# A change to a kernel

A Trainium2 kernel in Tile. Each change is traced through the code before it is run; then its result is given, and at the end why.

## The inputs

From the reference program:

~~~python
D_MODEL = 1024
BATCH = 1
SEQ = 1024
DEPTH = 1
CHUNK = 64
D_SHORT = D_MODEL
D_CONF = D_MODEL
SHORT_K = 3
CONF_K = 31
D_FF = -(-8 * D_MODEL // (3 * 256)) * 256
N_MOD = 6
EPS = 1e-6
LN_EPS = 1e-5
SPLITS = (D_SHORT, 2 * D_SHORT, 3 * D_SHORT,
          3 * D_SHORT + D_CONF, 3 * D_SHORT + 2 * D_CONF,
          3 * D_SHORT + 2 * D_CONF + D_MODEL)
D_IN = 3 * D_SHORT + 2 * D_CONF + 2 * D_MODEL
kernel_name = 'hybrid_shortconv_conformer_gated_block'
_drawn_inputs = setup_inputs
def setup_inputs(seed: int = 0) -> dict:
    key = jax.random.key(seed)
    ks = jax.random.split(key, 20)
    n = jax.random.normal
    d = D_MODEL
    return {
        'x': n(ks[0], (BATCH, SEQ, d), jnp.float32),
        'c': n(ks[1], (BATCH, d), jnp.float32),
        'w_ada': n(ks[2], (DEPTH, d, N_MOD * d), jnp.float32) * (0.5 * d ** -0.5),
        'b_ada': n(ks[3], (DEPTH, N_MOD * d), jnp.float32) * 0.02,
        'norm_mix_g': 1.0 + 0.05 * n(ks[4], (DEPTH, d), jnp.float32),
        'w_in': n(ks[5], (DEPTH, d, D_IN), jnp.float32) * d ** -0.5,
        'conv_short_w': n(ks[6], (DEPTH, SHORT_K, D_SHORT), jnp.float32) * SHORT_K ** -0.5,
        'w_short_out': n(ks[7], (DEPTH, D_SHORT, d), jnp.float32) * D_SHORT ** -0.5,
        'conv_conf_w': n(ks[8], (DEPTH, CONF_K, D_CONF), jnp.float32) * CONF_K ** -0.5,
        'conv_conf_b': n(ks[9], (DEPTH, D_CONF), jnp.float32) * 0.02,
        'conf_ln_g': 1.0 + 0.05 * n(ks[10], (DEPTH, D_CONF), jnp.float32),
        'conf_ln_b': n(ks[11], (DEPTH, D_CONF), jnp.float32) * 0.02,
        'w_conf_out': n(ks[12], (DEPTH, D_CONF, d), jnp.float32) * D_CONF ** -0.5,
        'w_o': n(ks[13], (DEPTH, d, d), jnp.float32) * d ** -0.5,
        'norm_ffn_g': 1.0 + 0.05 * n(ks[14], (DEPTH, d), jnp.float32),
        'w_ffn_in': n(ks[15], (DEPTH, d, 2 * D_FF), jnp.float32) * d ** -0.5,
        'w_ffn_out': n(ks[16], (DEPTH, D_FF, d), jnp.float32) * D_FF ** -0.5,
        'final_norm_g': 1.0 + 0.05 * n(ks[17], (d,), jnp.float32),
    }
def setup_inputs(seed=0):
    import zlib
    import numpy as np
    out = dict(_drawn_inputs(seed))
    spreads = {}
    factors = {'norm_mix_g': 3.012,
     'conv_conf_b': 25.169,
     'conf_ln_g': 46.514,
     'conf_ln_b': 64.0,
     'norm_ffn_g': 4.231}
    for name, (base, spread) in spreads.items():
        noise = np.random.default_rng([zlib.crc32(name.encode()), seed]).standard_normal(out[name].shape)
        drawn = base * np.exp(spread * noise) if base else spread * noise
        out[name] = __import__('jax').numpy.asarray(drawn.astype(out[name].dtype))
    for name, factor in factors.items():
        out[name] = (out[name] * factor).astype(out[name].dtype)
    return out
~~~

## The kernel

This version passes the check below. Parts that the changes do not touch are left out, as marked.

~~~python
from contextlib import ExitStack, contextmanager
import numpy as np
import concourse.bass as bass
import concourse.tile as tile
from concourse import mybir
from concourse._compat import with_exitstack
F32 = mybir.dt.float32
F32R = mybir.dt.float32r
AF = mybir.ActivationFunctionType
ALU = mybir.AluOpType
P = 128
D = 1024
T = 1024
H = 512
KC = D // P
DFF = 2816
FC = DFF // P
SK = 3
CK = 31
EPS = 1e-6
LN_EPS = 1e-5
V_GMIX, V_GFFN, V_GFIN, V_LNG, V_LNB, V_CB = (8 * i for i in range(6))
V_SW = 48
V_CW = V_SW + SK * KC
V_ADA = V_CW + CK * KC
NV = V_ADA + 48
ADA_ORDER = [b for k in range(KC) for b in (8 + k, k)] + list(range(16, 48))
LEAD = 7
WHOLE = 3
CLOCK = (7, 2, 6, 10)
KEPT = 3
SECOND = [*range(KC - KEPT, KC), *range(KC - KEPT)]
SQ_LAST = 2
X1_AT = 5
AHEAD = 2
PAIRS = [
# ... lines 37 to 41 left out
CONV_DUALS = 11.5
NORM_AT = 1
LAG = 2
APART = 3
POOL_LAST = (0, 3, 5)
PRODUCTS = "1265734"
GROUP, GROUPS = 3, 3
REST = 2 * GROUP * GROUPS
PIECES = [(0, 512), (512, 256), (768, 256)]
FILL = 248
@with_exitstack
def block_kernel(ctx: ExitStack, tc: tile.TileContext, x0, xT, c, vecs, ada, w_first, w_plain, w_duals,
                 w_short, w_conf, w_o, w_fi, w_fo, w_last, outT):
    nc = tc.nc
    def pool(name, bufs, **kw):
        return ctx.enter_context(tc.tile_pool(name=name, bufs=bufs, **kw))
    def open_pool(name, bufs, stack=None, **kw):
        p = tc.tile_pool(name=name, bufs=bufs, reuse_waits="tile", **kw)
        return p, (stack.enter_context(p) if stack else p.__enter__())
    def close(*pools):
        for p, _ in reversed(pools):
            p.__exit__(None, None, None)
# ... lines 64 to 76 left out
    def ps_tile(name):
        return psp.tile([P, H], F32, tag="ps", name=name)
    def ps2_tile(name):
        return ps2p.tile([P, H], F32, tag="ps2", name=name)
    def hl_tile(name, dt=F32R):
        return tp.tile([P, H], dt, tag="t", name=name)
    def s_tile(name, dt=F32):
        return hl_tile(name, dt)
    def g_tile(name):
        return gsp.tile([P, H], F32, tag="gs", name=name)
    def f32(t):
        return t.bitcast(F32)
    halves = (slice(0, H), slice(H, T))
    nc.gpsimd.memset(fill.tile([P, FILL], F32, name="fill"), 0.0)
    vec = cp.tile([P, NV], F32, name="vec")
    cs = cp.tile([P, D], F32, name="cs")
    ones = cp.tile([P, P], F32, name="ones")
    nc.vector.memset(ones, 1.0)
    eps1 = cp.tile([P, 1], F32, name="eps1")
    nc.vector.memset(eps1, EPS)
    eps2 = cp.tile([P, 1], F32, name="eps2")
    nc.vector.memset(eps2, LN_EPS)
    mod = cp.tile([P, 48], F32, name="mod")
    naff1 = cp.tile([P, KC], F32, name="naff1")
    aff2 = cp.tile([P, KC], F32, name="aff2")
    ng = cp.tile([P, V_LNG], F32, name="ng")
    wsum = cp.tile([P, CK // 2 * KC], F32, name="wsum")
    def col(base, k):
        return vec[:, base + k : base + k + 1]
    def modc(i):
        return mod[:, i : i + 1]
    raws = [rawp] * 3 + [rawbp] * 2
    def raw_tile(n=1024):
        raws.append(raws.pop(0))
        return raws[-1].tile([P, 1024], F32, tag="raw", name="raw")[:, :n]
    def load(src, n=1024):
        raw = raw_tile(n)
        nc.sync.dma_start(raw, src)
        return raw
    pool_los = []
    def weights(src, n=1024, after=(), lo_engine=nc.vector):
        return split_w(load(src, n), n, after, lo_engine)
    def split_w(raw, n, after=(), lo_engine=nc.vector):
        wh = whp.tile([P, 1024], F32R, tag="wh", name="wh")[:, :n]
        wl = wlp.tile([P, 1024], F32R, tag="wl", name="wl")[:, :n]
        with ExitStack() as order:
            for ins in after:
                order.enter_context(tc.issue_after(ins))
            hi = nc.scalar.copy(wh, raw)
            lo = lo_engine.tensor_tensor(wl, raw, f32(wh), ALU.subtract)
        split_w.hi, split_w.lo = hi.ins, lo.ins
        if n == T and lo_engine is nc.gpsimd:
            pool_los.append((hi.ins, lo.ins))
        return wh, wl
    def dual_units(mats, n, early=0, eng=nc.vector):
        a = {}
        def get(*blocks):
            for b in blocks:
                a[b] = load(mats[("11", "12", "21", "22").index(b)], n)
        def sums(which):
            if "1" in which:
                a["s1"] = a["22"] if early == 2 else raw_tile(n)
                eng.tensor_tensor(a["s1"], a["21"], a["22"], ALU.add)
            if "3" in which:
                eng.tensor_tensor(a["21"], a["21"], a["11"], ALU.add)
            if "2" in which:
                dual_units.ins = eng.tensor_tensor(a["11"], a["11"], a["s1"], ALU.add).ins
        def unit(m):
            if early == 2:
                get(*{"1": ("11",), "2": ("12",), "6": ("21", "22", "11"), "3": ("12",), "4": ("22",)}.get(m, ()))
            elif early:
                get(*{"1": ("11",), "2": ("12", "21", "22", "11")}.get(m, ()))
            elif m == "1":
                get("11", "12", "21", "22")
            if m in "12":
                w = split_w(a["1" + m], n, (), eng)
                if eng is nc.gpsimd:
                    sums("13" if m == "1" else "2")
                return w
            if m == "6" and eng is not nc.gpsimd:
                sums("132")
            if m == "3":
                eng.tensor_tensor(a["12"], a["12"], a["11"], ALU.add)
            return split_w(a[{"6": "11", "5": "s1", "7": "21", "3": "12", "4": "22"}[m]], n, (), eng)
        return {m: (lambda m=m: unit(m)) for m in PRODUCTS}
    plan = [None] * KC
    plan += [(w_plain[0], 1024)]
    for d in range(len(PAIRS) // 2):
        units = dual_units([w_duals[d, m] for m in range(4)], 1024, eng=nc.gpsimd)
        plan += [units[m] for m in PRODUCTS]
    plan += [(w_short[k], 1024, (), nc.gpsimd) for k in range(KC)]
    plan += [(w[k], 1024) for w in (w_conf, w_o) for ks in (range(KC), SECOND[KEPT:]) for k in ks]
    ready = []
    def next_w(ahead=AHEAD):
        fetch(ahead + 1)
        return ready.pop(0)
    def fetch(n):
        while plan and len(ready) < n:
            unit = plan.pop(0)
            ready.append(unit() if callable(unit) else weights(*unit))
    def modulation(i, raw=None):
        if raw is None:
            raw = load(ada[i])
        else:
            nc.sync.dma_start(raw, ada[i])
        modulation_of(i, raw)
    def modulation_of(i, raw):
        b = ADA_ORDER[i]
        nc.vector.tensor_tensor_reduce(
            out=raw, in0=raw, in1=cs, scale=1.0, scalar=col(V_ADA, b),
            op0=ALU.mult, op1=ALU.add, accum_out=modc(b),
        )
    def affine(dst, k, sc, gains, g):
        nc.vector.scalar_tensor_tensor(
            out=dst[:, k : k + 1], in0=modc(sc + k), scalar=1.0, in1=gains[:, g + k : g + k + 1],
            op0=ALU.add, op1=ALU.mult,
        )
    def mm3(outs, wsl, w, xs, first, last, again=False):
        if w[1] is None:
            for ps, x in zip(outs, xs):
                mm3.ins = nc.tensor.matmul(ps, w[0][:, wsl], x, start=first, stop=last).ins
            return
        wh, wl = w[0][:, wsl], w[1][:, wsl]
        for ps, (xh, xl) in zip(outs, xs):
            nc.tensor.matmul(ps, wh, xh, start=first, stop=False, skip_group_check=again)
            nc.tensor.matmul(ps, wh, xl, start=False, stop=False, skip_group_check=again)
        for ps, (xh, _) in zip(outs, xs):
            mm3.ins = nc.tensor.matmul(ps, wl, xh, start=False, stop=last, skip_group_check=again).ins
    def col_block(w, act, hs, name):
        outs = [ps_tile(f"{name}{h}") for h in hs]
        for k in range(KC):
            mm3(outs, slice(k * P, k * P + P), w, [act[k][h] for h in hs], k == 0, k == KC - 1)
        return outs
    def product(banks, m, t, evac=None, between=None, y_tile=ps2_tile, z_tile=ps_tile, onto=""):
        w = next_w()
        b = {"1": "x", "6": "x", "7": "x", "4": "x", "2": "y", "5": "z", "3": "z"}[m]
        n = len(t)
        for p in range(2):
            if (b, p) not in banks:
                banks[b, p] = {"x": ps_tile, "y": y_tile, "z": z_tile}[b](b)
            ps = banks[b, p]
            for k in range(n):
                c0 = (p * n + k) * P
                mm3([ps], slice(c0, c0 + P), w, [t[k]], m in "125" and m not in onto and k == 0, k == n - 1, m in "6734" + onto)
            if evac:
                evac(p, m, ps)
            if between and p == 0:
                between()
    def split(src, tile_of, name):
        hi, lo = tile_of(name + "h", dt=F32R), tile_of(name + "l", dt=F32R)
        nc.scalar.copy(hi, src)
        split.ins = nc.vector.tensor_tensor(lo, src, f32(hi), ALU.subtract).ins
        return hi, lo
    def t_pair(name):
        return hl_tile(name + "h"), hl_tile(name + "l")
    def t_split(src, hi, lo):
        t_split.act = nc.scalar.copy(hi, src).ins
        t_split.ins = nc.vector.tensor_tensor(lo, src, f32(hi), ALU.subtract).ins
    def minus(out, a, b):
        nc.vector.scalar_tensor_tensor(out=out, in0=a, scalar=-1.0, in1=b, op0=ALU.mult, op1=ALU.subtract)
    def rstd_start(ss, eps, name, n=H, tile_of=g_tile):
        r, t = tile_of(name + "r")[:, :n], tile_of(name + "t")[:, :n]
        ss = ss[:, :n]
        act = nc.scalar.activation(r, ss, AF.Abs_reciprocal_sqrt, bias=eps)
        return ss, eps, r, t, act.ins
    def rstd_end(ss, eps, r, t, exp):
        nc.vector.scalar_tensor_tensor(out=t, in0=r, scalar=-0.5, in1=r, op0=ALU.mult, op1=ALU.mult)
        nc.vector.scalar_tensor_tensor(out=t, in0=ss, scalar=eps, in1=t, op0=ALU.add, op1=ALU.mult)
        nc.vector.scalar_tensor_tensor(out=r, in0=t, scalar=1.5, in1=r, op0=ALU.add, op1=ALU.mult)
        return r
    def rstd_square(begun):
        ss, eps, r, q, _ = begun
        nc.scalar.activation(q, r, AF.Square, scale=0.5 ** 0.5)
        return ss, r, q
    def rstd_negative(ss, r, q):
        nc.vector.scalar_tensor_tensor(out=q, in0=ss, scalar=EPS, in1=q, op0=ALU.add, op1=ALU.mult)
        nc.vector.scalar_tensor_tensor(out=r, in0=q, scalar=1.5, in1=r, op0=ALU.subtract, op1=ALU.mult)
        return r
    def load_rsqrt(ins):
        with tc.issue_after(ins):
            nc.scalar.activation(cp.tile([P, 1], F32, name="rs"), ones[:, :1], AF.Abs_reciprocal_sqrt)
    def modulate(src, r, scale, shift, name, begun=None):
        begin = nc.vector.scalar_tensor_tensor(
            out=src, in0=src if begun is None else begun, scalar=scale, in1=r, op0=ALU.mult, op1=ALU.mult
# ... lines 261 to 265 left out
        hi, lo = hl_tile(name + "h"), hl_tile(name + "l")
# ... lines 267 to 270 left out
        nc.scalar.activation(src, src, AF.Identity, bias=shift)
        modulate.ins = begin.ins, act.ins, last.ins
        return hi, lo
    kept = []
    def first_w(k):
        w = next_w(min(AHEAD, KC - 1 - k))
        if k >= KC - KEPT:
            kept.append(w)
        return w
    def second_w(i):
        if i < KEPT:
            fetch(i)
            return kept.pop(0)
        return next_w()
    def first_operands(act, n=2):
        return [(second_w(i), act(i)) for i in range(n)]
    def row_blocks(act, n, name, ops, unit, joined=2):
        outs = [(ps_tile if o < 6 else ps2_tile)(f"{name}{o}") for o in range(n)]
        ops = list(ops)
# ... lines 290 to 300 left out
    x = {}
    def squares_x(src, acc=None, clock=0):
        for t in src:
            sq = g_tile("sq")
            act = nc.scalar.activation(sq, t, AF.Square, scale=1.0 / 32.0)
            if acc is None:
                acc = sq
            else:
                add = nc.vector.tensor_tensor(acc, acc, sq, ALU.add)
                if clock:
                    keep_clock(keep_clock.ins, clock, sq)
        squares_x.ins = act.ins, add.ins
        return acc
    def norm_start(acc, name, n=H, tile_of=g_tile, ss_tile=ps_tile):
        ss = ss_tile("ss")
        acc = acc if isinstance(acc, list) else [acc]
        for t in acc:
            norm_start.ins = nc.tensor.matmul(ss[:, :n], ones, t, start=t is acc[0], stop=t is acc[-1]).ins
        return rstd_start(ss, eps1, name, n, tile_of)
    u = []
    gate_dram = {(b, j): dram.tile([P, T], F32, name=f"gate_{b}{j}") for b in "ab" for j in range(KC)}
    def uc_tile(name, n=T + CK - 1, dt=F32):
        return ucp.tile([P, T + CK - 1], dt, tag="uc", name=name)[:, :n]
    def u_tile(j):
        t = uc_tile(f"u{j}")
        nc.vector.memset(t[:, : CK - 1], 0.0)
        return t
    def glu(j, h, gl, vc):
        if h == 0:
            u.append(u_tile(j))
        sig = g_tile("sig")
        nc.scalar.activation(sig, gl, AF.Sigmoid)
        nc.vector.tensor_tensor(u[j][:, CK - 1 + h * H : CK - 1 + (h + 1) * H], vc, sig, ALU.mult)
    def gate(b, j, h, ps):
        sig = g_tile("sig")
        nc.scalar.activation(sig, ps, AF.Sigmoid)
        nc.scalar.dma_start(gate_dram[b, j][:, halves[h]], sig)
    def keep_clock(ins, n, src=None):
        t = ps2_tile("clock")[:, :P]
        src = ones if src is None else src[:, :P]
        for _ in range(n):
            with tc.issue_after(ins) if ins else ExitStack():
                ins = nc.tensor.matmul(t, ones, src, start=True, stop=True).ins
        keep_clock.ins = ins
    hT = [[None, None] for _ in range(KC)]
    crow = diffp.tile([P, T + CK - 1], F32, tag="diff", name="diff")[:1, :D]
# ... lines 347 to 349 left out
    nc.scalar.activation(cp.tile([P, 1], F32, name="si"), ones[:, :1], AF.Silu)
# ... lines 351 to 363 left out
    keep_clock.ins = mm.ins
# ... lines 365 to 374 left out
    def lead_w(k):
        if k < WHOLE:
            return load(w_first[k], LEAD * P), None
        w = weights(w_first[k], LEAD * P, modulate.ins[:1])
        if k >= KC - KEPT:
            kept.append(w)
        return w
    def act_x(k, h):
        nonlocal rx_0, rx_1
        if h == 0:
            with ExitStack() as after:
                after.enter_context(tc.issue_after(modulate.ins[0] if k else squares_x.ins[1]))
                for i in range(2 * k, 2 * k + 2):
                    modulation(i, ucp.tile([P, T + CK - 1], F32, tag="uc", name="ada")[:, :D])
# ... lines 389 to 413 left out
    def again_w(i):
        if i < KEPT:
            fetch(i // 2)
            return kept.pop(0)
        return next_w(1 if i < KC - 2 else AHEAD)
# ... lines 419 to 428 left out
    KH = KC // 2
# ... lines 430 to 432 left out
        (b11, b12), (b21, b22) = ((x[i, 0], x[i, 1]) for i in (k, k + KH))
# ... lines 434 to 441 left out
    for h, ps in enumerate(col_block(next_w(), hT, (0, 1), "gb")):
# ... lines 443 to 448 left out
    q_dram = {}
    def q_store(j):
        q_dram[j] = dram.tile([P, T], F32, name=f"q{j}")
        nc.sync.dma_start(q_dram[j], sc[j])
    def short_conv(j, p, banks):
        sc[j] = uc_tile(f"sc{j}", T)
        for h, ps in enumerate(banks):
            nc.scalar.activation(ps, p[:, h * H : (h + 1) * H], AF.Copy, scale=col(V_SW, j))
        for h, ps in enumerate(banks):
            for s in range(1, SK):
                nc.vector.scalar_tensor_tensor(
                    out=ps if s < SK - 1 else sc[j][:, halves[h]], in0=p[:, h * H + s : (h + 1) * H + s],
                    scalar=col(V_SW + s * KC, j), in1=ps, op0=ALU.mult, op1=ALU.add,
                )
    reads = [(0.0, t_split.ins)]
    def plus(out, ps, b):
        plus.ins = nc.vector.tensor_tensor(out, ps, b, ALU.add).ins
    def times(out, a, b):
        plus.ins = nc.vector.tensor_tensor(out, a, b, ALU.mult).ins
    def minus_times(out, a, b):
        plus.ins = nc.vector.scalar_tensor_tensor(out=out, in0=a, scalar=-1.0, in1=b, op0=ALU.mult, op1=ALU.mult).ins
    late = []
    def run_late(ins):
        with tc.issue_after(ins):
            while late:
                late.pop(0)()
    def win_evac(d, pairs, banks):
        st = [{} for _ in pairs]
        def start(e, kind, j):
# ... lines 478 to 487 left out
            else:
                e["b"] = [None, g_tile("v")]
        def evac(i, m, ps):
            plus.ins = None
            read(i, m, ps)
            if plus.ins:
                reads.append((d + (2 * PRODUCTS.index(m) + i + 1) / (2 * len(PRODUCTS)), plus.ins))
        def read(i, m, ps):
            kind, j, *rest = pairs[i]
            e = st[i]
            if m in "165":
                if m == "5":
                    e["z"] = e["c"][1] if kind == "g" else g_tile("z")
                copy = nc.scalar.copy({"1": banks["y", i], "6": e.get("b", [0, 0])[1], "5": e.get("z")}[m], ps)
                if i:
                    run_late(copy.ins)
            elif m == "2":
                start(e, kind, j)
                if kind == "q":
                    times(sc[j][:, halves[0]], ps, sc[j][:, halves[0]])
                elif kind == "g":
                    nc.scalar.activation(e["b"][0], ps, AF.Sigmoid)
                else:
                    nc.scalar.copy(e["b"][0], ps)
            elif m == "7":
                z = banks["y", i] if kind == "q" else e["z"]
                plus(z, ps, e["z"])
                if kind == "g":
                    late.append(lambda: nc.scalar.activation(z, z, AF.Sigmoid, scale=-1.0))
                elif kind == "q":
                    minus_times(sc[j + 1][:, halves[1]], z, sc[j + 1][:, halves[1]])
            elif m == "3":
                b, z = e["b"][1], e["z"]
                if kind == "u":
                    nc.scalar.activation(z, z, AF.Sigmoid, scale=-1.0)
                plus(b if kind == "g" else ps, ps, b)
                if kind == "u":
                    times(b, ps, z)
                elif kind == "p":
                    minus_times(b, ps, z)
                elif kind == "q":
                    times(sc[j][:, halves[1]], ps, sc[j][:, halves[1]])
                else:
                    late.append(lambda: nc.scalar.activation(b, b, AF.Sigmoid))
            elif kind == "u":
                nc.scalar.activation(ps, ps, AF.Sigmoid, scale=-1.0)
                times(e["b"][0], ps, e["b"][0])
            elif kind == "p":
                minus_times(e["b"][0], ps, e["b"][0])
                late.append(lambda: short_conv(j, e["p"], [banks["x", p] for p in range(2)]))
            elif kind == "q":
                minus_times(sc[j + 1][:, halves[0]], ps, sc[j + 1][:, halves[0]])
                for n in range(2):
                    q_store(j + n)
            else:
                nc.scalar.activation(e["c"][0], ps, AF.Sigmoid, scale=-1.0)
                late.append(lambda: [nc.scalar.dma_start(gate_dram[g], t) for g, t in zip((j, *rest), e["t"])])
        return evac
    qT = [[None, None] for _ in range(KC)]
    def q_load(j, h):
        qT[j][h] = t_pair(f"q{j}{h}")
        nc.sync.dma_start(f32(qT[j][h][1]), q_dram[j][:, halves[h]])
    def q_split(j, h):
        hi, q = qT[j][h]
        nc.scalar.copy(hi, f32(q))
        with tc.issue_after(reads[-1][1]):
            nc.vector.tensor_tensor(q, f32(q), f32(hi), ALU.subtract)
    taps = vec[:, V_CW : V_CW + CK // 2 * 2 * KC].rearrange("p (j two k) -> p j two k", two=2, k=KC)
    with tc.issue_after(modulate.ins[0]):
        nc.vector.tensor_tensor(wsum.rearrange("p (j k) -> p j k", k=KC), taps[:, :, 0], taps[:, :, 1], ALU.add)
    cv_dram = [dram.tile([P, T], F32, name=f"cv{j}") for j in range(KC)]
    NE = (T + CK - 1) // 2
    TAPS = CK // 2 * 3 + 2
    def read_at(t):
        return max((r for r in reads if r[0] <= t), key=lambda r: r[0])[1]
    def conv(j):
        eo = u[j].rearrange("p (n two) -> p n two", two=2)
        ev, od = eo[:, :, 0], eo[:, :, 1]
        diff = diffp.tile([P, T + CK - 1], F32, tag="diff", name="diff")
        d, e = diff[:, :NE], diff[:, NE : 2 * NE - 1]
        with tc.issue_after(read_at(j * CONV_DUALS / KC)):
            nc.vector.tensor_tensor(d, ev, od, ALU.subtract)
            nc.vector.tensor_tensor(e, ev[:, 1:], od[:, : NE - 1], ALU.subtract)
        a0, a1 = ps2_tile("c0"), ps2_tile("c1")
        n = 0
        def tap(out, src, s, wt, acc):
            nonlocal n
            n += 1
            with tc.issue_after(read_at((j * TAPS + n) * CONV_DUALS / (KC * TAPS))):
                tap.ins = nc.vector.scalar_tensor_tensor(
                    out=out, in0=src[:, s : s + H], scalar=wt, in1=acc, op0=ALU.mult, op1=ALU.add
                ).ins
        with tc.issue_after(read_at(j * CONV_DUALS / KC)):
            nc.vector.tensor_scalar(a0, od[:, :H], wsum[:, j : j + 1], col(V_CB, j), ALU.mult, ALU.add)
        for s in range(1, CK // 2 + 1):
            last = s == CK // 2
            tap(a0, od, s, col(V_CW + 2 * s * KC, j) if last else wsum[:, s * KC + j : s * KC + j + 1], a0)
        for s in range(CK // 2):
            tap(eo[:, :H, 1] if s == CK // 2 - 1 else a1, e, s, col(V_CW + (2 * s + 1) * KC, j), a1 if s else a0)
        for s in range(CK // 2 + 1):
            tap(eo[:, :H, 0] if s == CK // 2 else a0, d, s, col(V_CW + 2 * s * KC, j), a0)
    def add_conv(j):
        hi, lo = pool_los[min(int((j + 1) * CONV_DUALS * 7 / KC) + 5, 7 * n_duals + 1)]
        with tc.issue_after(hi):
            nc.scalar.dma_start(cv_dram[j], u[j][:, :T])
        with tc.issue_after(lo):
            for h in range(2):
                nc.gpsimd.tensor_tensor(tot[h], tot[h], u[j][:, halves[h]], ALU.add)
    cv = []
    tot = [hl_tile(f"tot{h}", dt=F32) for h in range(2)]
    for t in tot:
        nc.gpsimd.memset(t, 0.0)
    def ln_mean():
        mu = []
        for h in range(2):
            mps = ps_tile("mu")
            nc.tensor.matmul(mps, ones, tot[h], start=True, stop=True)
            nc.scalar.activation(tot[h], mps, AF.Copy, scale=1.0 / D)
            mu.append(tot[h])
        return mu
    sqs = [None, None]
    def ln_square(j):
        cv.append(uc_tile(f"cv{j}", T))
        nc.sync.dma_start(cv[j], cv_dram[j])
        for h in range(2):
            nc.vector.tensor_tensor(cv[j][:, halves[h]], cv[j][:, halves[h]], mu[h], ALU.subtract)
            sq = g_tile("sq")
            nc.scalar.activation(sq, cv[j][:, halves[h]], AF.Square, scale=1.0 / 32.0)
            if j == 0:
                sqs[h] = sq
            else:
                nc.vector.tensor_tensor(sqs[h], sqs[h], sq, ALU.add)
    def ln_rstd(sqs):
        rs = []
        for h in range(2):
            var = ps_tile("var")
            nc.tensor.matmul(var, ones, sqs[h], start=True, stop=True)
            rs.append(rstd_start(var, eps2, f"rl{h}"))
        return [rstd_end(*r) for r in rs]
    n_duals = len(PAIRS) // 2
    ring = [[ps_tile("bank") for _ in range(2)] for _ in "xyz"]
    for d in range(n_duals):
        banks = {(b, p): ring[(d + i) % 3][p] for i, b in enumerate("xyz") for p in range(2)}
        evac = win_evac(d, PAIRS[2 * d : 2 * d + 2], banks)
        for i, m in enumerate(PRODUCTS):
            product(banks, m, th[m], evac, onto="2")
            if d == n_duals - 1:
                for n in range(4 * i, min(4 * i + 4, 2 * KC)):
                    q_load(n // 2, n % 2)
                for n in range(4 * i - 8, 4 * i - 4):
                    if 0 <= n < 2 * KC:
                        q_split(n // 2, n % 2)
    while late:
        late.pop(0)()
    zs = {}
    def act_b(k, h):
        z = cv[k][:, halves[h]]
        with ExitStack() as order:
            if (KC - 1, 1) in ma:
                order.enter_context(tc.issue_after(ma["ins"]))
            nc.vector.tensor_tensor(z, z, rl[h], ALU.mult)
        nc.scalar.activation(z, z, AF.Silu, bias=col(V_LNB, k), scale=col(V_LNG, k))
        zs[k, h] = split(z, s_tile, "zs")
    order_b = [(k, 0) for k in range(KC)] + [(k, 1) for k in SECOND]
    def next_b(i):
        if i + 1 < 2 * KC:
            act_b(*order_b[i + 1])
        loaded.append((24 + i, load(ada[24 + i])))
        if len(loaded) > 1:
            with tc.issue_after(split.ins):
                modulation_of(*loaded.pop(0))
        return zs[order_b[i]]
    for j in range(KC):
        conv(j)
        add_conv(j)
    ma = {}
    loaded = []
    for j in range(KC):
        for h, ps in enumerate(col_block(next_w(), qT, (0, 1), "ya")):
            ga = g_tile("ga")
            nc.gpsimd.dma_start(ga, gate_dram["a", j][:, halves[h]])
            ma[j, h] = s_tile(f"ma{j}{h}")
            ma["ins"] = nc.vector.tensor_tensor(ma[j, h], ps, ga, ALU.mult).ins
        if j == 0:
            mu = ln_mean()
        if j < 5:
            for i in range((0, 1, 3, 5, 7)[j], (1, 3, 5, 7, 8)[j]):
                ln_square(i)
        if j == 5:
            rl = ln_rstd(sqs)
        if j == KC - 2:
            act_b(0, 0)
        if loaded:
            with tc.issue_after(ma["ins"]):
                modulation_of(*loaded.pop())
        if j < KC - 2:
            loaded.append((16 + j, load(ada[16 + j])))
    modulation(22)
    modulation(23)
    mg = [[None, None] for _ in range(KC)]
    def join(o, h, g):
        nc.vector.tensor_tensor(g, g, ma[o, h], ALU.add)
        mg[o][h] = split(g, hl_tile, f"mg{o}{h}")
    ops = ()
    for h in range(2):
        yb = row_blocks(lambda i: next_b(KC * h + i), KC, "yb", ops, second_w if h else first_w)
        if h == 0:
            ops = first_operands(lambda i: next_b(KC + i))
        gs = []
        for o in range(KC):
            g = g_tile("gb")
            nc.gpsimd.dma_start(g, gate_dram["b", o][:, halves[h]])
            nc.vector.tensor_tensor(g, yb[o], g, ALU.mult)
            gs.append(g)
            if o >= 4:
                join(o - 4, h, gs[o - 4])
        for o in range(KC - 4, KC):
            join(o, h, gs[o])
    modulation_of(*loaded.pop())
    x1 = [None] * KC
    x1_dram = [dram.tile([P, T], F32, name=f"x1_dram{j}") for j in range(KC)]
    def mix(i, h):
        j = SECOND[i] if h else i
        xr = g_tile("xr")
        nc.gpsimd.dma_start(xr, xT[j, :, halves[h]])
        (o,) = col_block((second_w if h else first_w)(i), mg, (h,), "mix")
        if h == 0:
            x1[j] = ucp.tile([P, T + CK - 1], F32, tag="uc", name=f"x1{j}")[:, :T]
        dst = x1[j][:, halves[h]]
        nc.vector.scalar_tensor_tensor(out=dst, in0=o, scalar=modc(16 + j), in1=xr, op0=ALU.mult, op1=ALU.add)
        nc.gpsimd.dma_start(x1_dram[j][:, halves[h]], dst)
        sq = nc.scalar.activation(xr, dst, AF.Square, scale=1.0 / 32.0)
        if i == KC - 1:
            load_rsqrt(sq.ins)
        if i == 0:
            sums[h] = xr
        else:
            nc.vector.tensor_tensor(sums[h], sums[h], xr, ALU.add)
    def h2_of(k, h, r2, hi_lo=None):
        t = x1[k][:, halves[h]]
        nc.vector.scalar_tensor_tensor(out=t, in0=t, scalar=aff2[:, k : k + 1], in1=r2, op0=ALU.mult, op1=ALU.mult)
        if hi_lo:
            hi, lo = hi_lo
            nc.scalar.activation(hi, t, AF.Identity, bias=modc(24 + k))
            nc.vector.scalar_tensor_tensor(
                out=lo, in0=t, scalar=modc(24 + k), in1=f32(hi), op0=ALU.add, op1=ALU.subtract
            )
        nc.scalar.activation(t, t, AF.Identity, bias=modc(24 + k))
        return t
    ts = {m: [None] * (KC // 2) for m in PRODUCTS}
    def norm_2_first():
        r2 = rstd_end(*norm_start(sums[0], "r2"))
        for k in range(KC):
            ts["12"[k // KH]][k % KH] = hl = t_pair(f"h2{k}")
            h2_of(k, 0, r2, hl)
    t2 = []
    def norm_2_half(k, r2):
        h2_of(k, 1, r2)
        b22 = h2_of(k + KH, 1, r2)
        b11, b12 = (x1[k][:, s] for s in halves)
        nc.vector.tensor_tensor(b11, b11, b12, ALU.subtract)
        t2.append(hl_tile("t2", dt=F32))
        minus(t2[k], b11, b22)
        ts["6"][k] = t_pair("t2")
        t_split(t2[k], *ts["6"][k])
    def norm_2_sums(m):
        b12, b22 = ([x1[k + i][:, halves[1]] for k in range(KH)] for i in (0, KH))
        b21 = [x1[k + KH][:, halves[0]] for k in range(KH)]
        with tc.issue_after(t_split.ins), tc.issue_after(t_split.act):
            for k in range(KH):
                if m == "7":
                    nc.vector.tensor_tensor(b12[k], b22[k], b12[k], ALU.subtract)
                elif m == "4":
                    minus(b21[k], t2[k], b21[k])
            for k in range(KH):
                ts[m][k] = t_pair("t" + m)
                t_split({"5": x1[k][:, halves[0]], "7": b12[k], "3": b22[k], "4": b21[k]}[m], *ts[m][k])
    sums = {}
    for h in range(2):
        for i in range(KC):
            mix(i, h)
            if h == 1 and i == 0:
                for k in range(KC):
                    affine(aff2, k, 32, vec, V_GFFN)
                norm_2_first()
    N_IN = FC // 2
    EARLY = [2, 2, 1] + [0] * (N_IN - 3)
    in_units = [dual_units([w_fi[d, m] for m in range(4)], 1024, EARLY[d]) for d in range(N_IN)]
    in_order = [(0, "1"), (0, "2"), (1, "1"), (1, "2"), (2, "1")] + [(d, m) for d in range(2) for m in PRODUCTS[2:]]
    in_order += [(d, m) for d in range(2, N_IN) for m in PRODUCTS if (d, m) != (2, "1")]
    def in_unit(d, m):
        if (d, m) in ((0, "7"), (0, "3"), (0, "4"), (1, "6")):
            with tc.issue_after(t_split.ins), tc.issue_after(t_split.act):
                return in_units[d][m]()
        return in_units[d][m]()
    plan += [lambda d=d, m=m: in_unit(d, m) for d, m in in_order]
    ha = {}
    in_banks = [{} for _ in range(N_IN)]
    def in_tile(d, m):
        if m == "1" or (m == "6" if d == 0 else m == "5" and d > 1):
            return g_tile("g" + m)
        return hl_tile("g" + m, dt=F32) if d == 0 else gip.tile([P, H], F32, tag="g", name="g" + m)
    first_4 = []
    @contextmanager
    def behind(d, *what):
        with ExitStack() as order:
            if d == 0:
                for ins in what:
                    order.enter_context(tc.issue_after(ins))
            yield
    def in_evac(d):
        def evac(p, m, ps):
            f = 2 * d + p
            if m in "165":
                ha[f, m] = t = in_tile(d, m)
                nc.scalar.copy(t, ps)
            elif m == "2":
                nc.vector.tensor_tensor(ha[f, "1"], ps, ha[f, "1"], ALU.add)
            elif m == "7":
                t = ha[f, "5"]
                with behind(d, t_split.ins):
                    nc.vector.tensor_tensor(t, ps, t, ALU.add)
                nc.scalar.activation(t, t, AF.Silu, scale=-1.0)
            elif m == "3":
                t = ha[f, "6"]
                with behind(d, dual_units.ins):
                    nc.vector.tensor_tensor(t, ps, t, ALU.add)
                if d == 0:
                    first_4[:] = split_w.hi, split_w.lo
                with behind(d, split_w.lo):
                    nc.vector.tensor_tensor(t, t, ha[f, "5"], ALU.mult)
            else:
                t = gip.tile([P, H], F32, tag="g", name="g4")
                with behind(d, *first_4):
                    nc.scalar.activation(t, ps, AF.Silu, scale=-1.0)
                    in_evac.ins = nc.vector.tensor_tensor(t, t, ha[f, "1"], ALU.mult).ins
                ha[f, "4"] = t
        return evac
    hid_dram = {}
    def store(key, src):
        s = stagep.tile([P, T], F32R, tag="stage", name="stage")
        t_split(src, s[:, :H], s[:, H:])
        hid_dram[key] = dram.tile([P, T], F32R, name="hid" + "_".join(map(str, key)))
        nc.gpsimd.dma_start(hid_dram[key], s)
    def hid_set(d):
        (b11, b12), (b21, b22) = ((ha[2 * d + p, "4"], ha[2 * d + p, "6"]) for p in range(2))
# ... lines 834 to 840 left out
        t2 = gip.tile([P, H], F32, tag="g", name="t2")
# ... lines 842 to 850 left out
    def t_load(key):
        hl = t_pair("t")
        for t, s in zip(hl, halves):
            nc.gpsimd.dma_start(t, hid_dram[key][:, s])
        return hl
    to = {}
    def group_load(g, m):
        to[g, m] = [t_load((g * GROUP + i, m)) for i in range(GROUP)]
    def in_product(d, m, between=None):
        late = EARLY[d] == 1
        if late and m == "2":
            for p in range(2):
                in_evac(d)(p, "1", in_banks[d]["x", p])
        product(in_banks[d], m, ts[m], None if late and m == "1" else in_evac(d), between,
                z_tile=ps2_tile if d in (0, 2) else ps_tile)
        if d == N_IN - 1:
            group_load(0, m)
    ss = ps_tile("ss")
    r2 = None
    def norm_2_start():
        nonlocal r2
        r2 = norm_start(sums[1], "r2", ss_tile=lambda name: ss)
# ... lines 873 to 877 left out
    for i, (d, m) in enumerate(in_order[5:]):
# ... lines 879 to 890 left out
        if m == PRODUCTS[-1]:
            if 2 <= d < 6:
                with tc.issue_after(in_evac.ins):
                    for b in range(40 + 2 * (d - 2), 42 + 2 * (d - 2)):
                        modulation(b, x1ap.tile([P, T], F32, tag="x1", name="ada"))
            hid_set(d)
    ng2 = cp.tile([P, KC], F32, name="ng2")
    nc.vector.tensor_scalar(ng2, mod[:, 40:48], -1.0, None, ALU.mult)
    x1 = [x1ap.tile([P, T], F32, tag="x1", name=f"x1{j}") for j in range(2)]
# ... lines 900 to 903 left out
    x1 += [x1bp.tile([P, T], F32, tag="x1", name=f"x1{j}") for j in range(2, KC)]
    for j in (4, 5, 2, 3, 6, 7):
        nc.gpsimd.dma_start(x1[j], x1_dram[j])
    def out_evac(d):
        def evac(p, m, ps):
            low = m in "574"
            j = 2 * d + p + 4 * low
            dst = x1[j][:, halves[m in "6537"]]
            nc.vector.scalar_tensor_tensor(
                out=dst, in0=ps, scalar=ng2[:, j : j + 1] if low else modc(40 + j), in1=dst, op0=ALU.mult, op1=ALU.add
            )
        return evac
# ... lines 916 to 941 left out
    LAST = len(PIECES) - 1
    def wide_tile(name):
        return hl_tile(name, dt=F32)
    def on_pool(i, j):
        return i < LAST or j in POOL_LAST
    def piece_out(i, j):
        at, n = PIECES[i]
# ... lines 949 to 955 left out
        evac = nc.vector.scalar_tensor_tensor(out=dst, in0=o, scalar=modc(40 + j), in1=dst, op0=ALU.mult, op1=ALU.add)
        piece_out.ins = evac.ins
# ... lines 958 to 964 left out
    def piece_sum(i, j):
        with tc.issue_after(piece_out.ins):
            nc.vector.tensor_tensor(sqs[0], sqs[0], sqs[j], ALU.add)
    def piece_scale(i, rf):
        at, n = PIECES[i]
# ... lines 970 to 987 left out
    def piece_norm(i, parts):
        n = PIECES[i][1]
        ss, r, q = (t[:, :n] for t in (ps_tile("ss"), wide_tile("rf"), wide_tile("rq")))
        for part in parts:
            nc.tensor.matmul(ss, ones, part, start=part is parts[0], stop=part is parts[-1])
        rstd_start(ss, eps1, "rf", n, lambda name: r)
        nc.scalar.activation(q, r, AF.Square, scale=0.5 ** 0.5)
        return ss, r, q
    def piece_rstd(i, ss, r, q):
        n = PIECES[i][1]
        t = ps2_tile("rft")[:, :n]
        nc.vector.scalar_tensor_tensor(out=t, in0=ss, scalar=EPS, in1=q, op0=ALU.add, op1=ALU.mult)
        out = ps2_tile("rf")[:, :n] if i == LAST else r
        nc.vector.scalar_tensor_tensor(out=out, in0=t, scalar=1.5, in1=r, op0=ALU.subtract, op1=ALU.mult)
        return out
    for i in range(len(PIECES)):
        acc, sqs = sqs[0] if i else None, []
        lag = LAG if i == LAST else 0
        for j in range(KC):
# ... lines 1007 to 1011 left out
            if i and j == NORM_AT + 2:
                with tc.issue_after(piece_out.ins):
                    rf = piece_rstd(i - 1, *norm)
                piece_scale(i - 1, rf)
    piece_scale(LAST, piece_rstd(LAST, *piece_norm(LAST, [sqs[0]] + sqs[KC - APART :])))
def _chunks(v):
    return v.reshape(-1, P).T
def _cols(w, blocks):
    w = w.reshape(KC, P, -1, P).transpose(2, 1, 0, 3)
    return np.ascontiguousarray(w[blocks]).reshape(len(blocks), P, KC * P)
def _duals(w, rows, ks):
    w = w.reshape(w.shape[0] // P, P, -1, P)
    n = len(rows[0]) // 2
    return np.stack([
        w[list(k)][:, :, list(r)].reshape(len(k), P, n, 2, P).transpose(2, 1, 3, 0, 4).reshape(n, P, -1)
        for r in rows for k in ks
    ], axis=1)
def kernel(**inputs):
# ... lines 1030 to 1039 left out
    j = list(range(KC))
    bs, cc, vs, vc, gl, ga, gb = ([8 * n + m for m in j] for n in range(7))
    n = LEAD // 2
    lead = [b for m in j[:n] for b in (gl[m], vc[m])] + gb[:1]
    at = {"u": lambda m: (vc[m], gl[m]), "p": lambda m: (cc[m], vs[m]), "q": lambda m: (bs[m], bs[m + 1]),
          "g": lambda *gs: [(ga if b == "a" else gb)[m] for b, m in gs]}
    pairs = [at[kind](*a) for kind, *a in PAIRS]
    w_fi, w_fo = i["w_ffn_in"][0], i["w_ffn_out"][0]
    arrays = {
        "x0": x[:H].T.reshape(KC // 2, 2, P, H).transpose(0, 2, 1, 3).reshape(KC // 2, P, T),
        "xT": x.T.reshape(KC, P, T),
        "c": i["c"],
        "vecs": vecs,
        "ada": i["w_ada"][0].reshape(D, 48, P).transpose(1, 2, 0)[ADA_ORDER],
        "w_first": w_in.reshape(KC, P, -1, P)[:, :, lead].reshape(KC, P, LEAD * P),
        "w_plain": _cols(w_in, gb[1:2]),
        "w_duals": _duals(w_in, list(zip(*pairs)), [range(KC // 2), range(KC // 2, KC)]),
        "w_short": _cols(i["w_short_out"][0], j),
        "w_conf": i["w_conf_out"][0].reshape(KC, P, D),
        "w_o": _cols(i["w_o"][0], j),
        "w_fi": _duals(w_fi, [[FC + f for f in range(FC)], list(range(FC))], [range(KC // 2), range(KC // 2, KC)]),
        "w_fo": np.stack([_duals(w_fo, [range(4), range(4, 8)], [range(f, f + 2 * GROUP, 2), range(f + 1, f + 2 * GROUP, 2)])
                          for f in range(0, REST, 2 * GROUP)]),
        "w_last": w_fo[REST * P :].reshape(-1, 2, P, 2, H).transpose(0, 3, 2, 1, 4).reshape(-1, 2, P, 1024),
    }
    nc = bacc.Bacc("TRN2", target_bir_lowering=False, num_devices=1, dynamic_dma_scratch_size=4096)
    feeds, args = {}, []
    for name, a in arrays.items():
        feeds[f"in_{name}"] = np.ascontiguousarray(a)
        args.append(nc.dram_tensor(f"in_{name}", a.shape, F32, kind="ExternalInput").ap())
    args.append(nc.dram_tensor("outT", (KC, P, T), F32, kind="ExternalOutput").ap())
# ... lines 1071 to 1076 left out
~~~

## The check

Each version is built for the chip and then run in the instruction-level simulator with its race detector on. The run must end, and the outputs must be finite and agree with the reference within bounds. A version can fail by a data race, a semaphore race, a deadlock, NaN or inf, wrong values, a read of memory that it has not written, or a refusal by the build. The simulator fills memory that was never written with NaN and refuses most reads of bytes that still belong to an earlier tile. Tile gives a tile its slot at its first write; tiles of one tag take their slots in the order in which the code first writes them, while other ready work may be reordered; a deadlock over slots is found when the kernel is built.

## Change 1, to the kernel above

~~~diff
--- before.py
+++ after.py
@@ -159,12 +159,38 @@
                 eng.tensor_tensor(a["12"], a["12"], a["11"], ALU.add)
             return split_w(a[{"6": "11", "5": "s1", "7": "21", "3": "12", "4": "22"}[m]], n, (), eng)
         return {m: (lambda m=m: unit(m)) for m in PRODUCTS}
+    def apart_units(mats, eng):
+        a = {}
+        def add(out, x, y):
+            eng.tensor_tensor(out, x, y, ALU.add)
+            return out
+        def get(b):
+            return load(mats[("11", "12", "21", "22").index(b)])
+        def unit(m):
+            if m in "12":
+                raw = get("1" + m)
+            elif m == "6":
+                for b in ("21", "22", "11"):
+                    a[b] = get(b)
+                a["s1"] = add(raw_tile(), a["21"], a["22"])
+                raw = a["s2"] = add(raw_tile(), a["11"], a["s1"])
+            elif m == "7":
+                raw = add(a["21"], a["21"], a["11"])
+            elif m == "3":
+                raw = get("12")
+                add(raw, raw, a["s2"])
+            else:
+                raw = a["s1" if m == "5" else "22"]
+            return split_w(raw, 1024, (), eng)
+        return {m: (lambda m=m: unit(m)) for m in PRODUCTS}
     plan = [None] * KC
     plan += [(w_plain[0], 1024)]
     for d in range(len(PAIRS) // 2):
         units = dual_units([w_duals[d, m] for m in range(4)], 1024, eng=nc.gpsimd)
         plan += [units[m] for m in PRODUCTS]
-    plan += [(w_short[k], 1024, (), nc.gpsimd) for k in range(KC)]
+    ya_order = [(d, m) for m in "12" for d in range(2)] + [(d, m) for d in range(2) for m in PRODUCTS[2:]]
+    ya_units = [apart_units([w_short[d, m] for m in range(4)], nc.gpsimd) for d in range(2)]
+    plan += [ya_units[d][m] for d, m in ya_order]
     plan += [(w[k], 1024) for w in (w_conf, w_o) for ks in (range(KC), SECOND[KEPT:]) for k in ks]
     ready = []
     def next_w(ahead=AHEAD):
@@ -543,15 +569,42 @@
                 nc.scalar.activation(e["c"][0], ps, AF.Sigmoid, scale=-1.0)
                 late.append(lambda: [nc.scalar.dma_start(gate_dram[g], t) for g, t in zip((j, *rest), e["t"])])
         return evac
-    qT = [[None, None] for _ in range(KC)]
-    def q_load(j, h):
-        qT[j][h] = t_pair(f"q{j}{h}")
-        nc.sync.dma_start(f32(qT[j][h][1]), q_dram[j][:, halves[h]])
-    def q_split(j, h):
-        hi, q = qT[j][h]
-        nc.scalar.copy(hi, f32(q))
-        with tc.issue_after(reads[-1][1]):
-            nc.vector.tensor_tensor(q, f32(q), f32(hi), ALU.subtract)
+    tq = {m: [None] * KH for m in PRODUCTS}
+    b = {}
+    def q_load(i, h):
+        for k in range(KH):
+            b[i, h, k] = hl_tile(f"q{i}{h}", F32 if (i, h) == (0, 1) else F32R)
+            nc.sync.dma_start(f32(b[i, h, k]), q_dram[k + KH * i][:, halves[h]])
+    def q_split(m):
+        for k in range(KH):
+            if m in "123":
+                src = lo = b["123".index(m) > 0, m == "3", k]
+                hi = hl_tile(f"q{m}h")
+            else:
+                src = b[m, k]
+                hi, lo = t_pair(f"q{m}")
+            nc.scalar.copy(hi, f32(src))
+            with tc.issue_after(reads[-1][1]):
+                nc.vector.tensor_tensor(lo, f32(src), f32(hi), ALU.subtract)
+            tq[m][k] = hi, lo
+    def q_sum(m):
+        for k in range(KH):
+            b11, b12, b21, b22 = (f32(b[i, h, k]) for i in range(2) for h in range(2))
+            b[m, k] = b[0, 1, k] if m == "7" else hl_tile(f"q{m}", F32)
+            with tc.issue_after(reads[-1][1]):
+                if m == "7":
+                    nc.vector.tensor_tensor(b12, b22, b12, ALU.subtract)
+                elif m == "5":
+                    nc.vector.tensor_tensor(b[m, k], b11, b12, ALU.subtract)
+                elif m == "6":
+                    minus(b[m, k], b["5", k], b22)
+                else:
+                    minus(b[m, k], b["6", k], b21)
+    q_steps = [
+        lambda: [q_load(0, 0), q_load(0, 1)], lambda: [q_load(1, 0), q_load(1, 1)], lambda: [q_sum("5"), q_split("1")],
+        lambda: [q_sum("6"), q_sum("7")], lambda: [q_sum("4"), q_split("2")], lambda: q_split("6"),
+        lambda: [q_split("5"), q_split("7")], lambda: q_split("3"), lambda: q_split("4"),
+    ]
     taps = vec[:, V_CW : V_CW + CK // 2 * 2 * KC].rearrange("p (j two k) -> p j two k", two=2, k=KC)
     with tc.issue_after(modulate.ins[0]):
         nc.vector.tensor_tensor(wsum.rearrange("p (j k) -> p j k", k=KC), taps[:, :, 0], taps[:, :, 1], ALU.add)
@@ -600,10 +653,10 @@
     def ln_mean():
         mu = []
         for h in range(2):
-            mps = ps_tile("mu")
+            mps = ps2_tile("mu")
             nc.tensor.matmul(mps, ones, tot[h], start=True, stop=True)
-            nc.scalar.activation(tot[h], mps, AF.Copy, scale=1.0 / D)
-            mu.append(tot[h])
+            mu.append(hl_tile(f"mu{h}", dt=F32))
+            nc.scalar.activation(mu[h], mps, AF.Copy, scale=1.0 / D)
         return mu
     sqs = [None, None]
     def ln_square(j):
@@ -620,7 +673,7 @@
     def ln_rstd(sqs):
         rs = []
         for h in range(2):
-            var = ps_tile("var")
+            var = ps2_tile("var")
             nc.tensor.matmul(var, ones, sqs[h], start=True, stop=True)
             rs.append(rstd_start(var, eps2, f"rl{h}"))
         return [rstd_end(*r) for r in rs]
@@ -632,58 +685,78 @@
         for i, m in enumerate(PRODUCTS):
             product(banks, m, th[m], evac, onto="2")
             if d == n_duals - 1:
-                for n in range(4 * i, min(4 * i + 4, 2 * KC)):
-                    q_load(n // 2, n % 2)
-                for n in range(4 * i - 8, 4 * i - 4):
-                    if 0 <= n < 2 * KC:
-                        q_split(n // 2, n % 2)
+                q_steps.pop(0)()
     while late:
         late.pop(0)()
     zs = {}
     def act_b(k, h):
         z = cv[k][:, halves[h]]
         with ExitStack() as order:
-            if (KC - 1, 1) in ma:
+            if len(ma) > 2 * KC:
                 order.enter_context(tc.issue_after(ma["ins"]))
             nc.vector.tensor_tensor(z, z, rl[h], ALU.mult)
         nc.scalar.activation(z, z, AF.Silu, bias=col(V_LNB, k), scale=col(V_LNG, k))
         zs[k, h] = split(z, s_tile, "zs")
+    def load_b(i):
+        loaded.append((i, load(ada[i])))
+        if len(loaded) > 1:
+            with tc.issue_after(split.ins):
+                modulation_of(*loaded.pop(0))
     order_b = [(k, 0) for k in range(KC)] + [(k, 1) for k in SECOND]
     def next_b(i):
         if i + 1 < 2 * KC:
             act_b(*order_b[i + 1])
-        loaded.append((24 + i, load(ada[24 + i])))
-        if len(loaded) > 1:
-            with tc.issue_after(split.ins):
-                modulation_of(*loaded.pop(0))
+        load_b(16 + i)
         return zs[order_b[i]]
     for j in range(KC):
         conv(j)
         add_conv(j)
     ma = {}
     loaded = []
-    for j in range(KC):
-        for h, ps in enumerate(col_block(next_w(), qT, (0, 1), "ya")):
+    def ya_evac(d, banks):
+        st = {}
+        def out(i, row, h, op, ps):
+            j = 4 * d + 2 * i + row
             ga = g_tile("ga")
             nc.gpsimd.dma_start(ga, gate_dram["a", j][:, halves[h]])
             ma[j, h] = s_tile(f"ma{j}{h}")
-            ma["ins"] = nc.vector.tensor_tensor(ma[j, h], ps, ga, ALU.mult).ins
-        if j == 0:
+            op(ma[j, h], ps, ga)
+            ma["ins"] = plus.ins
+        def evac(i, m, ps):
+            if m == "1":
+                if d == 1:
+                    banks["y", i] = ps2_tile("y")
+                nc.scalar.copy(banks["y", i], ps)
+            elif m in "65":
+                st[m, i] = s_tile("vz")
+                nc.scalar.copy(st[m, i], ps)
+            elif m == "2":
+                out(i, 0, 0, times, ps)
+            elif m == "7":
+                z = ps2_tile("z")
+                plus(z, ps, st["5", i])
+                out(i, 1, 1, minus_times, z)
+            elif m == "3":
+                plus(ps, ps, st["6", i])
+                out(i, 0, 1, times, ps)
+            else:
+                out(i, 1, 0, minus_times, ps)
+        return evac
+    ya_banks = [{(bank, p): ring[(n_duals + n) % 3][p] for bank, n in (("x", 2 * d), ("y", 1), ("z", 1)) for p in range(2)}
+                for d in range(2)]
+    ya_evacs = [ya_evac(d, banks) for d, banks in enumerate(ya_banks)]
+    for i, (d, m) in enumerate(ya_order):
+        product(ya_banks[d], m, tq[m], ya_evacs[d], onto="2")
+        if q_steps:
+            q_steps.pop(0)()
+        if i == 0:
             mu = ln_mean()
-        if j < 5:
-            for i in range((0, 1, 3, 5, 7)[j], (1, 3, 5, 7, 8)[j]):
-                ln_square(i)
-        if j == 5:
+        elif i <= KC:
+            ln_square(i - 1)
+        elif i == KC + 2:
             rl = ln_rstd(sqs)
-        if j == KC - 2:
+        elif i == 12:
             act_b(0, 0)
-        if loaded:
-            with tc.issue_after(ma["ins"]):
-                modulation_of(*loaded.pop())
-        if j < KC - 2:
-            loaded.append((16 + j, load(ada[16 + j])))
-    modulation(22)
-    modulation(23)
     mg = [[None, None] for _ in range(KC)]
     def join(o, h, g):
         nc.vector.tensor_tensor(g, g, ma[o, h], ALU.add)
@@ -703,7 +776,6 @@
                 join(o - 4, h, gs[o - 4])
         for o in range(KC - 4, KC):
             join(o, h, gs[o])
-    modulation_of(*loaded.pop())
     x1 = [None] * KC
     x1_dram = [dram.tile([P, T], F32, name=f"x1_dram{j}") for j in range(KC)]
     def mix(i, h):
@@ -766,6 +838,10 @@
     for h in range(2):
         for i in range(KC):
             mix(i, h)
+            if h == 0:
+                load_b(32 + i)
+            if (h, i) == (0, KC - 1):
+                modulation_of(*loaded.pop())
             if h == 1 and i == 0:
                 for k in range(KC):
                     affine(aff2, k, 32, vec, V_GFFN)
@@ -1054,7 +1130,7 @@
         "w_first": w_in.reshape(KC, P, -1, P)[:, :, lead].reshape(KC, P, LEAD * P),
         "w_plain": _cols(w_in, gb[1:2]),
         "w_duals": _duals(w_in, list(zip(*pairs)), [range(KC // 2), range(KC // 2, KC)]),
-        "w_short": _cols(i["w_short_out"][0], j),
+        "w_short": _duals(i["w_short_out"][0], [j[::2], j[1::2]], [range(KC // 2), range(KC // 2, KC)]),
         "w_conf": i["w_conf_out"][0].reshape(KC, P, D),
         "w_o": _cols(i["w_o"][0], j),
         "w_fi": _duals(w_fi, [[FC + f for f in range(FC)], list(range(FC))], [range(KC // 2), range(KC // 2, KC)]),
~~~

### Trace

1. Diff inventory.
   - `apart_units`: Pool-engine weight sums in the raw tiles, then `wh`/`wl`.
   - `plan`: eight `w_short` units become 14, in `ya_order`.
   - `tq`, `b`, `q_load`, `q_split`, `q_sum`, `q_steps`: tag "t" tiles, read from `q_dram`.
   - `ln_mean`, `ln_rstd`: PSUM moves to tag "ps2"; `mu` gets new "t" tiles.
   - Last dual: pops `q_steps`. `act_b` condition: `len(ma) > 2 * KC`.
   - `load_b`: modulations 16..31 go to `next_b`, 32..39 to the first half of `mix`.
   - `ya_evac`, `ya_banks`: ring banks reused, ps2 tiles for "y" and "z".
   - Host: `w_short` becomes `_duals`, shape (2, 4, 128, 1024).

2. Do weights and rows agree? `_duals` with rows `[0,2,4,6]`, `[1,3,5,7]` gives d=0, p=0,1 even blocks 0,2 and odd blocks 1,3. `j = 4 * d + 2 * i + row` names the same blocks. The stack order is 11, 12, 21, 22, which `get` indexes. Contraction halves are blocks 0..3 and 4..7, matching `q_dram[k + KH * i]`. Consistent.

3. Is the algebra that of the passing scheme? Weights: s1=21+22, s2=11+s1, "7"=21+11, "3"=12+s2, as in `dual_units`. Activations: "5"=b11-b12, "6"=-b5-b22, "7"=b22-b12, "4"=-b6-b21, as in `norm_2_half`/`norm_2_sums`. "2" takes `b[True, False, k]`, the same key as b[1,0]; "3" takes b[1,1]. Outputs 2→(row 0, h 0), 7→(1,1) negated, 3→(0,1), 4→(1,0) negated match the "q" kind in `win_evac`. Signs hold.

4. Does an in-place low part destroy a source too early? Split "1" overwrites b11, but `q_sum("5")` precedes it in the same step. b12 is overwritten by sum "7" after "5" read it. b21 is read by sum "4" before split "2". b22 is read by "6" and "7" before split "3". b6 is read by "4", then split. Each low part is written as F32R by `tensor_tensor`; b12's F32 tile never feeds a matmul. Closed.

5. Are operands ready? Seven steps run in the last dual; splits "3" and "4" run after `ya_order` entries 0 and 1. Product "3" is first at entry 7, "4" at entry 8. Every `q_store` key must exist one step earlier than before: j=4..7 are now loaded after product "2". `q_store` is called only at a dual's "4", and the old loads of j=0..7 finished at product index 3 of the last dual, so no q pair can sit in that dual. Names exist.

6. Tag "t" slots. The printed calls show pairs for th: 7×4×2 = 56 tiles, though the lines that make them are left out. Cumulative new tiles per step: 8, 16, 24, 28, 36, 44, 60. th frees 8, 16, …, 56. At step 6, split "5" reaches 52 within 56+4 (b6 freed); split "7" reaches 60 within 64 (b5 freed). Split "3" gives 64 against 68 (b12 freed); mu gives 66. Split "4" gives 74, after tq["1"] frees 8 (76), plus tot's 2 and b4's as it goes. `ma` and `st` add 4 by entry 3 (78), when tq["2"] has freed 8 more; at the end 98 are met by further releases. No cycle if th sits in this pool.

7. Raw tiles: five rotate. Unit "6" holds 21, 22, 11, s1, s2, exactly five. The next `get("12")` falls in the class of 21, which the "7" split released. For d=1 the first load is in the class of d=0's 22, released by unit "4". Does a modulation load intrude? The loads in the ya loop are removed, so none. `load_b` holds one raw between calls and releases it after roughly two more loads, before its class returns. Closed.

8. Ring banks. `LEAD` 7 plus one plain leaves 48 column blocks, four per dual, so `n_duals` is 12. The last dual has x=ring[2], y=ring[0], z=ring[1]. ya d=0 has x=ring[0], y=z=ring[1]; d=1 has x=ring[2], z=ring[1]. Does y collide with z in d=0? y is written by evac "1", accumulated by "2" and consumed at entry 2; "5" restarts ring[1] at entry 5. d=1's "5" at entry 10 comes after entry 7 read z. x of d=1 keeps ring[2] alone through d=0. Closed; the accesses are tracked by Tile.

9. Product "2" has start False, so it needs the written-bits over a ScalarE copy. The PSUM page of the Trainium skill says that such writes neither set nor clear bits. For d=0, ring[1] got all 512 columns set in the last dual. For d=1, y is a ps2 tile. `ln_mean` comes immediately before and its matmuls write all 512 columns with start. If both mu tiles took one slot, the other would keep bits from earlier use; `keep_clock` sets only 128 columns. `row_blocks` sends outputs 6 and up to ps2 at full width, and a seven-column lead would renew the bits after the clock, but the lead lines are partly left out. A residual risk, with no failure shown.

10. ps2 occupancy: conv's c0/c1 end, then mu twice, y twice (entries 1–3), z at entry 6, var at 10, z at 11. Two at a time suffice. Keeping mu in ps would have met six live ring tiles, so the move is needed. `mu[h]` is appended before its activation writes it.

11. Engine legality: `plus(z, ps, st)`, `plus(ps, ps, st)` and `times(ma, ps, ga)` have one PSUM input each, satisfying the PSUM page's limit for VectorE. Pool operands (`raw`, `wl`) are SBUF. `minus` in `q_sum` is SBUF only.

12. `add_conv` indexes `pool_los` up to 7·12+1=85. At that point 84 dual entries plus two prefetched ya units exist, and `split_w` appends them since n is 1024 on Pool. Index valid.

13. Modulation order: columns 16..23 are done in `next_b` before `mix` reads `modc(16 + j)`. `load_b(32 + i)` pops 31..38, and the pop at (0, 7) handles 39, before `affine(aff2, …)` at h=1, i=0. `act_b(0, 0)` at entry 12 follows `rl` at entry 10, with `ma` holding at most 15 keys, so no early order edge. `ln_square` covers 0..7 at entries 1..8.

14. Weighing: no certain fault appears. The riskiest new access is d=1's "2" accumulating onto the ps2 "y" tile; the full-width `nc.tensor.matmul(mps, ones, tot[h], start=True, stop=True)` closes it when the slots alternate. Second is the "t" tag pressure, closed by the count in step 6. The forecast is a pass.

Verdict before the run: it passes the check (chance of passing: 77 in 100).

### Result

The version passed the check.

## Why change 1 passed

A near version deadlocked:

~~~text
DeadlockException: Deadlock detected!
Tile mu_4525 (needed by I-4526, InstMatmult from kernel.py::654) is waiting for a slot of tag 'ps2' of pool 'ps2' (bufs=2); all of that tag's slots are held by y_4423, y_4424.
Tile wh_4721 (needed by I-4723, InstTensorCopy from kernel.py::125) is waiting for a slot of tag 'wh' (without tag= or offset=, a tile's tag is its name) of pool 'wh' (bufs=3); all of that tag's slots are held by wh_4587, wh_4634, wh_4679.
Tile raw_5009 (needed by I-5010, InstDMACopy from kernel.py::114) is waiting for a slot of tag 'raw' (without tag= or offset=, a tile's tag is its name) of pool 'raw' (bufs=3); all of that tag's slots are held by raw_4773, raw_4775, raw_4777.
[cut]
~~~

From that version to this one (the hunks that bear on the fault; one other is left out):

~~~diff
--- before.py
+++ after.py
@@ -722,4 +725,6 @@
         def evac(i, m, ps):
             if m == "1":
+                if d == 1:
+                    banks["y", i] = ps2_tile("y")
                 nc.scalar.copy(banks["y", i], ps)
             elif m in "65":
@@ -738,9 +743,6 @@
                 out(i, 1, 0, minus_times, ps)
         return evac
-    ya_banks = []
-    for d in range(2):
-        y = ring[(n_duals + 1) % 3] if d == 0 else [ps2_tile("y") for _ in range(2)]
-        ya_banks.append({(b, p): (ring[(n_duals + n) % 3] if b != "y" else y)[p]
-                         for b, n in (("x", 2 * d), ("y", 1), ("z", 1)) for p in range(2)})
+    ya_banks = [{(bank, p): ring[(n_duals + n) % 3][p] for bank, n in (("x", 2 * d), ("y", 1), ("z", 1)) for p in range(2)}
+                for d in range(2)]
     ya_evacs = [ya_evac(d, banks) for d, banks in enumerate(ya_banks)]
     for i, (d, m) in enumerate(ya_order):
@@ -748,9 +750,9 @@
         if q_steps:
             q_steps.pop(0)()
-        if i == 1:
+        if i == 0:
             mu = ln_mean()
-        elif 2 <= i < 2 + KC:
-            ln_square(i - 2)
-        elif i == 2 + KC:
+        elif i <= KC:
+            ln_square(i - 1)
+        elif i == KC + 2:
             rl = ln_rstd(sqs)
         elif i == 12:
~~~

The ps2 tag has two slots, and d=1's "y" takes both: `nc.scalar.copy(banks["y", i], ps)` writes them at entry 1 and they are read last in the "2" evacuation at entry 3. A ps2 tile whose first write falls between those entries gets no slot until a y tile is released.

This version calls `mu = ln_mean()` at `i == 0`. Both mu tiles are written and read by `AF.Copy` before the first y, and var (entry 10) and z (entries 6 and 11) fall outside the y interval.

The near version called it at `i == 1`. Its message shows `mu_4525` waiting on `y_4423` and `y_4424`. Creating the y tiles earlier, as it did, changes nothing, because a slot is given at the first write.

The likely return edge is tag "t". `mu[h]` is an `hl_tile` written before the `ma` tiles of the "2" products in code order, and y is released only when `times` writes `ma`. So mu waits for y, y for ma, and ma for mu. The message is cut, and of this cycle it prints only the first edge; the stalled wh and raw tiles, which it also prints, look like consequences. The deciding rule, slot at first write and first writes of a tag in code order, is stated with the check; the ps2 holders come from the message.

The trace in hindsight. The forecast was right. Step 10 decided it: it lists mu before y and finds that two slots suffice, but it never asks what a mu one entry later would do, nor follows the tie through tag "t".

Step 5, "one step earlier than before", holds only for j=2..5. It is false for j=6 and 7: loaded after product index 3, now after index 1, two steps. It is false for j=0 and 1 too, which are loaded after index 0 in both versions. Step 6, "at the end 98", omits the zs pair that `act_b(0, 0)` writes at entry 12: 100.

Step 6's capacity of 56 and step 9's lead remark rest on left-out lines. The pass settles the slot-cycle doubt of steps 6 and 10, and for the simulator the written-bits doubt of step 9; the chip was not run.

To carry over. When a statistic's PSUM tiles move to a small tag shared with an accumulator that takes all of its slots and is held across several products, place their first write before or after that whole interval, and check whether the accumulator's release needs a tile ordered behind the statistic's output in another tag.
